# A change to a kernel

A Trainium2 kernel in Tile. Each change is traced through the code before it is run; then its result is given, and at the end why.

## The inputs

From the reference program:

~~~python
D_MODEL = 1024
BATCH = 1
SEQ = 256
DEPTH = 2
GRID_W = 64
CTX_LEN = 256
N_MIXERS = 4
MIX_RET, MIX_NAT, MIX_POOL, MIX_SWA = 0, 1, 2, 3
N_RET = len(range(MIX_RET, DEPTH, N_MIXERS))
N_NAT = len(range(MIX_NAT, DEPTH, N_MIXERS))
N_POOL = len(range(MIX_POOL, DEPTH, N_MIXERS))
N_SWA = len(range(MIX_SWA, DEPTH, N_MIXERS))
EPS = 1e-6
NEG_INF = -1e30
ROPE_BASE = 10000.0
FFN_HIDDEN = 2816
RET_HEADS = 4
RET_QK_DIM = D_MODEL // RET_HEADS
RET_V_DIM = 2 * RET_QK_DIM
RET_CHUNK = 128
NAT_HEADS = 16
NAT_HEAD_DIM = D_MODEL // NAT_HEADS
NAT_KH = 8
NAT_KW = 16
POOL_WINDOWS = (2, 4, 8, 16)
POOL_GROUPS = len(POOL_WINDOWS)
POOL_GROUP_DIM = D_MODEL // POOL_GROUPS
SWA_Q_HEADS = 16
SWA_KV_HEADS = 4
SWA_HEAD_DIM = D_MODEL // SWA_Q_HEADS
SWA_WINDOW = 128
SWA_BLOCK = 128
RMS_EPS = 1e-6
Q_BLOCK = 128
NEG_INF_2 = -1e30
T5_BUCKETS = 32
T5_MAX_EXACT = T5_BUCKETS // 2
T5_MAX_DISTANCE = 1024
DIFF_HEADS = 4
DIFF_HEAD_DIM = 64
MOBA_HEADS = 4
MOBA_HEAD_DIM = 128
def setup_inputs(seed=0):
    out = dict(first_inputs(seed))
    for name, value in second_inputs(seed + 1).items():
        if name != "x":
            out[name + "_2"] = value
    return out
def setup_inputs(seed=0):
    import zlib
    import numpy as np
    out = dict(_drawn_inputs(seed))
    spreads = {}
    factors = {'norm_g': 3.723,
     'ret_gn_g': 8.0,
     'nat_rpb': 8.0,
     'mla_q_norm_2': 5.756,
     'mla_kv_norm_2': 2.858}
    for name, (base, spread) in spreads.items():
        noise = np.random.default_rng([zlib.crc32(name.encode()), seed]).standard_normal(out[name].shape)
        drawn = base * np.exp(spread * noise) if base else spread * noise
        out[name] = jnp.asarray(drawn.astype(out[name].dtype))
    for name, factor in factors.items():
        out[name] = (out[name] * factor).astype(out[name].dtype)
    return out
~~~

## The kernel

This version passes the check below. Parts that the changes do not touch are left out, as marked.

~~~python
import math
from contextlib import ExitStack
from functools import partial
from types import SimpleNamespace
import numpy as np
import concourse.bass as bass
from concourse import mybir
F32 = mybir.dt.float32
F32R = mybir.dt.float32r
BF = mybir.dt.bfloat16
I32 = mybir.dt.int32
AF = mybir.ActivationFunctionType
OP = mybir.AluOpType
AX = mybir.AxisListType
D = 1024
NK = 8
FH = 22
EPS = 1e-6
NEG = -1e30
NSLOT = 71
LAM_INIT = [0.8 - 0.6 * math.exp(-0.3 * l) for l in range(2)]
class _Nop:
    def __getattr__(self, name):
        return self
    def __call__(self, *a, **k):
        return self
    def __getitem__(self, i):
        return self
    def __iter__(self):
        return iter(())
NOP = _Nop()
class _Pinned:
    def __init__(self, tc, engine):
        self.tc, self.engine = tc, engine
    def __getattr__(self, name):
        f = getattr(self.engine, name)
        def g(*a, **k):
            return self.tc.keep_in_program_order(f(*a, **k))
        return g
class Pipe:
    def __init__(self):
        self.units = []
        self.pending = []
        self.spacing = 1
        self.credit = 1.0
    def add(self, stages):
        self.units.append(list(stages))
    def tick(self):
        if self.pending and self.credit >= 1 and self.pending[0][1]():
            self.add(self.pending.pop(0)[0])
            self.credit -= 1
        self.credit = min(self.credit + 1.0 / self.spacing, 1.5)
        for u in self.units:
            f = u.pop(0)
            if f:
                f()
        self.units = [u for u in self.units if u]
        return bool(self.units or self.pending)
class Prog:
    def __init__(self, nc, tc, ctx, io, plan):
        self.io = io
        self.tc = tc
        self.rec = plan is None
        self.plan = [] if plan is None else plan
        if self.rec:
            self.nc = self.pinned = NOP
        else:
            self.nc = nc
            self.pinned = SimpleNamespace(vector=_Pinned(tc, nc.vector), scalar=_Pinned(tc, nc.scalar),
                                          tensor=_Pinned(tc, nc.tensor), gpsimd=nc.gpsimd, sync=nc.sync)
            pool = lambda n, b, **k: ctx.enter_context(tc.tile_pool(name=n, bufs=b, **k))
            self.cpool = pool("const", 1)
            self.spool = pool("slots", 1)
            self.wst = pool("wst", 3)
            self.wsp = pool("wsp", 4)
            self.mst = pool("mst", 2)
            self.junkp = pool("junk", 1)
            self.sm = pool("small", 3)
            self.pp = pool("psum", 8, space=bass.MemoryType.PSUM)
            self.dpool = pool("dram", 1, space=bass.MemoryType.DRAM)
        self.free_slots = list(range(NSLOT))
        self.where = {}
        self.nget = self.ndma = self.nsplit = 0
        self.staged = {}
        self.ready = {}
        self.bg = []
        self.tail256 = False
        self.acc = self.acc_last = None
    def const(self, name, shape, dt=F32):
        if self.rec:
            return NOP
        return self.cpool.tile(shape, dt, name=name)
    def small(self, n, dt=F32):
        if self.rec:
            return NOP
        return self.sm.tile([128, n], dt, name=f"sm{n}")
    def psum(self):
        if self.rec:
            return NOP
        return self.pp.tile([128, 512], F32, name="ps")
    def slot(self, dt=F32):
        if self.rec:
            return NOP
        i = self.free_slots.pop(0)
        t = self.spool.tile([128, 512], dt, name=f"s{i}")
        self.where[id(t)] = (i, t)
        return t
    def rslot(self):
        return self.slot(F32R)
    def free(self, *ts):
        if self.rec:
            return
        for t in ts:
            i, _ = self.where.pop(id(t))
            self.free_slots.append(i)
    STAGE = 3
    SPLIT = 4
    def _dma_to(self, n):
        while self.ndma < min(n, len(self.plan)):
            ap, a, b, _ = self.plan[self.ndma]
            t = self.wst.tile([128, 1024], F32, name="wst")
            v = t[:, :a * b].rearrange("p (a b) -> p a b", a=a)
            self.nc.sync.dma_start(v, ap)
            self.staged[self.ndma] = v
            self.ndma += 1
    def ensure(self, n):
        if self.rec:
            return
        n = min(self.nget + n, len(self.plan))
        while self.nsplit < n:
            i = self.nsplit
            if self.plan[i][3]:
                if i > self.nget:
                    break
                self._dma_to(i + 1)
                self.ready[i] = self.staged.pop(i)
                self.nsplit += 1
                continue
            self._dma_to(i + 1)
            v = self.staged.pop(i)
            a, b = self.plan[i][1:3]
            h = self.wsp.tile([128, 1024], F32R, name="wh")
            l = self.wsp.tile([128, 1024], F32R, name="wl")
            h = h[:, :a * b].rearrange("p (a b) -> p a b", a=a)
            l = l[:, :a * b].rearrange("p (a b) -> p a b", a=a)
            self.nc.scalar.activation(h, v, AF.Copy)
            self.nc.vector.tensor_sub(l, v, h.bitcast(F32))
            self.ready[i] = (h, l)
            self.nsplit += 1
            self._dma_to(self.nsplit + self.STAGE)
    def get(self, ap, a, b, raw=False, ahead=2):
        if self.rec:
            self.plan.append((ap, a, b, raw))
            return (NOP, NOP)
        assert self.plan[self.nget][1:] == (a, b, raw), (self.nget, a, b)
        self.ensure(1 if raw else 1 + ahead)
        r = self.ready.pop(self.nget)
        self.nget += 1
        if self.bg and not raw and ahead:
            self.bg.pop(0)()
        return r
    def drain_bg(self):
        while self.bg:
            self.bg.pop(0)()
    def mm3(self, out, w, x, start, stop):
        mm = self.nc.tensor.matmul
        mm(out, w[0], x[0], start=start, stop=False)
        mm(out, w[0], x[1], start=False, stop=False)
        mm(out, w[1], x[0], start=False, stop=stop)
    def gemm(self, out, w, xs, k0=0, nk=None, first=True, last=True):
        nk = nk or len(xs)
        for i in range(nk):
            self.mm3(out, (w[0][:, i], w[1][:, i]), xs[k0 + i],
                     first and i == 0, last and i == nk - 1)
    def lead(self, src, halves, mm):
        for i, hv in enumerate(halves):
            src.stats(hv)
            src.bcast(hv)
            for k in range(NK):
                src.make(k, hv)
                if i + 1 < len(halves):
                    if k == 3:
                        src.stats(halves[i + 1])
# ... lines 184 to 187 left out
    def group(self, chunks, halves, src):
        accs = [self.psum() for _ in chunks]
        def mm(k, hv):
            _, a, b = hv
            hi, lo = src.x[k]
            for p, w in zip(accs, chunks):
                self.mm3(p[:, a:b], (w[0][:, k], w[1][:, k]), (hi[:, a:b], lo[:, a:b]), k == 0, k == NK - 1)
        self.lead(src, halves, mm)
        return src.x, accs
    def tail(self, halves, steps, src):
        for f in steps(halves[0]):
            f()
        s = steps(halves[1])
        for i, f in enumerate(s):
            f()
            if i == (0 if len(s) == 3 else 1):
                src.stats(halves[0])
            if i == (1 if len(s) == 3 else 2):
                src.bcast(halves[0])
                src.make(0, halves[0])
                src.make(1, halves[0])
    def split(self, hi, lo, src, scale=None):
        nc = self.nc
        if scale is None:
            nc.scalar.activation(hi, src, AF.Copy)
            nc.vector.tensor_sub(lo, src, hi.bitcast(F32))
        else:
            nc.scalar.activation(hi, src, AF.Copy, scale=scale)
            nc.vector.scalar_tensor_tensor(lo, src, scale, hi.bitcast(F32), op0=OP.mult, op1=OP.subtract)
    def st_add(self, src, a, b, last=False):
        nc = self.nc
        if self.acc is None:
            self.acc = self.slot()
            nc.scalar.activation(self.acc[:, a:b], src, AF.Square)
        else:
            sq = self.slot()
            nc.scalar.activation(sq[:, a:b], src, AF.Square)
            if last:
                self.acc_last = sq
            else:
                nc.vector.tensor_add(self.acc[:, a:b], self.acc[:, a:b], sq[:, a:b])
                self.free(sq)
    def pow_rstd(self, out, src, n, inv):
        self.nc.vector.tensor_scalar(out, src, inv, EPS, op0=OP.mult, op1=OP.add)
        self.nc.gpsimd.tensor_tensor(out, out, self.mhalf[:, :n], op=OP.pow)
    def st_rstd(self, a, b, last=True):
        nt = (b - a) // 128
        r = self.small(4)
        def sums(x):
            ps = self.psum()
            for t in range(nt):
                self.nc.tensor.matmul(ps[:, t:t + 1], x[:, a + t * 128:a + (t + 1) * 128], self.ones[:, :1],
                                      start=True, stop=True)
            return ps[:, :nt]
        if self.acc_last is None:
# ... lines 243 to 249 left out
        if last:
            self.free(*[x for x in (self.acc, self.acc_last) if x is not None])
            self.acc = self.acc_last = None
        return r
    def bcast(self, r, nt):
        rb = self.psum()
        for t in range(nt):
            self.nc.tensor.matmul(rb[:, t * 128:(t + 1) * 128], r[:, t:t + 1].to_broadcast([128, 128]),
                                  self.ident, start=True, stop=True)
        return rb
    def ada(self, l, j, halves):
        prog, nc = self, self.nc
        T = halves[-1][2]
        class Src:
            def __init__(self):
                self.x = [None] * NK
                self.r, self.rb, self.done = {}, {}, set()
                self.tiles = []
            def stats(self, hv):
                v, a, b = hv
                if v not in self.r:
                    self.r[v] = prog.st_rstd(a, b, b == T)
            def bcast(self, hv):
                v, a, b = hv
                if v not in self.rb:
                    self.rb[v] = prog.bcast(self.r[v], (b - a) // 128)
            def make(self, k, hv):
                v, a, b = hv
                if (k, v) in self.done:
                    return
                self.done.add((k, v))
                if self.x[k] is None:
                    self.x[k] = prog.rslot(), prog.rslot()
                    self.tiles.extend(self.x[k])
                    self.x[k] = tuple(t[:, :T] for t in self.x[k])
                hi, lo = self.x[k]
                u = prog.slot()
                gs, sh = prog.mp(l, j, 1, k, v), prog.mp(l, j, 0, k, v)
                nc.vector.scalar_tensor_tensor(u[:, a:b], prog.h[k][:, a:b], gs, self.rb[v][:, :b - a],
                                               op0=OP.mult, op1=OP.mult)
                nc.scalar.activation(hi[:, a:b], u[:, a:b], AF.Identity, bias=sh)
                nc.vector.scalar_tensor_tensor(lo[:, a:b], u[:, a:b], sh, hi.bitcast(F32)[:, a:b],
                                               op0=OP.add, op1=OP.subtract)
                prog.free(u)
        return Src()
    def mp(self, l, j, kind, k, v):
        return self.P[l][:, 3 * j + kind, k, v:v + 1]
    def mod_tiles(self, l, group):
        j = group // 3
        nv = 2 if l == 0 or group in (0, 1, 2, 3, 4) else 1
        out = [(l, group, k, nv) for k in range(NK)]
        return out
    def queue_mod(self, groups):
        if self.rec:
            return
        tiles = [x for l, g in groups for x in self.mod_tiles(l, g)]
        state = {"next": 0, "st": {}}
        def dma(n):
            while state["next"] < min(n, len(tiles)):
                l, g, k, nv = tiles[state["next"]]
                t = self.mst.tile([128, 1024], F32, name="mst")
                self.nc.sync.dma_start(t, self.io["wm"][l, g * NK + k])
                state["st"][state["next"]] = t
                state["next"] += 1
        def one(i):
            def f():
                dma(i + 2)
                l, g, k, nv = tiles[i]
                t = state["st"].pop(i)
                for v in range(nv):
                    junk = self.junkp.tile([128, 1024], BF, name="junk")
                    self.pinned.vector.scalar_tensor_tensor(
                        junk, t, 1.0, self.sb[:, v], op0=OP.mult, op1=OP.mult,
                        accum_out=self.P[l][:, g, k, v:v + 1])
                if k == NK - 1:
                    self.mod_params(l, g, nv)
            return f
        self.bg += [one(i) for i in range(len(tiles))]
    def mod_params(self, l, g, nv):
        nc = self.nc
        p = self.P[l][:, g, :, :nv]
        nc.vector.tensor_add(p, p, self.bm[:, l, g, :].unsqueeze(2).to_broadcast([128, NK, nv]))
        j, kind = divmod(g, 3)
        if kind == 1:
            nc.vector.scalar_tensor_tensor(p, p, 1.0, self.ng[:, l, j, :].unsqueeze(2).to_broadcast([128, NK, nv]),
                                           op0=OP.add, op1=OP.mult)
        elif kind == 2 and j != 1:
            nc.vector.tensor_scalar(p, p, 0.5, None, op0=OP.mult)
    def ffn(self, l, f, j, halves, src, nxt, hook=None):
        nc, io = self.nc, self.io
        T = halves[-1][2]
        G = []
# ... lines 342 to 361 left out
        for m in range(2, FH):
# ... lines 363 to 368 left out
            evac(*ab)
            if T == 256 and m in hook:
                hook[m]()
        self.free(*src.tiles)
        parts = ((0, 8), (8, 8), (16, 6))
        for m in range(NK - 1 if T == 512 else NK):
# ... lines 375 to 378 left out
            if m == NK - 1:
                self.ensure(3)
            self.residual(l, j, m, p, halves, True)
            if m == 1 and hook and T == 512:
                hook()
            if m >= 1 and T == 256:
                src = src2 = nxt() if m == 1 else src2
                for k in range(m + 1):
                    src.make(k)
        if T == 512:
# ... lines 389 to 391 left out
            def steps(hv):
                _, a, b = hv
                g = [(t[0][:, a:b], t[1][:, a:b]) for t in G]
                def step(w, k0, n):
                    def fn():
                        self.gemm(p[:, a:b], w, g, k0, n, k0 == 0, k0 == 16)
                        if k0 == 16:
                            self.residual(l, j, m, p, [hv], True)
                    return fn
                return [step(w, k0, n) for w, (k0, n) in zip(ws, parts)]
            src = nxt()
            self.tail(halves, steps, src)
            self.ensure(1)
        if T == 512:
            self.free(*[t for g in G for t in g])
# ... lines 407 to 409 left out
    def residual(self, l, j, m, p, halves, stats):
        for v, a, b in halves:
            self.nc.vector.scalar_tensor_tensor(self.h[m][:, a:b], p[:, a:b], self.mp(l, j, 2, m, v),
                                                self.h[m][:, a:b], op0=OP.mult, op1=OP.add)
        if stats:
            a, b = halves[0][1], halves[-1][2]
            self.st_add(self.h[m][:, a:b], a, b, m == NK - 1 and b - a == 256 and self.tail256)
    def ret_tables(self):
        nc, io = self.pinned, self.io
        d, z, s, t = (self.small(8) for _ in range(4)) if not self.rec else (NOP,) * 4
        lg = self.const("lg", [128, 8])
        w = [self.const(f"lgw{i}", [128, 8]) for i in range(5)]
# ... lines 422 to 443 left out
        for h in range(4):
            f, b = slice(h, h + 1), slice(4 + h, 5 + h)
            row = []
            for jt in range(2):
                x = dif[:, jt * 256:jt * 256 + 256]
# ... lines 449 to 455 left out
                self.free(u)
                row.append(tab)
            tabs.append(row)
        self.free(dif)
        self.tabs = tabs
    def ret(self, l, j, src, nxt):
        nc, io = self.nc, self.io
        HV = [(0, 0, 256), (1, 256, 512)]
# ... lines 464 to 469 left out
        H = [dict() for _ in range(4)]
# ... lines 471 to 488 left out
        def qk(h):
# ... lines 490 to 493 left out
            else:
                ps = []
                for i in range(2):
# ... lines 497 to 500 left out
                    if i == 0:
                        H[h]["q"] = rope(ps[0], ps[1], 1.0)
            if "q" not in H[h]:
                H[h]["q"] = rope(ps[0], ps[1], 1.0)
            H[h]["k"] = rope(ps[2], ps[3], 1.0 / 16)
        def tokmajor(i, h):
            ps = [self.psum() for _ in range(4)]
            for c in range(4):
                w = self.get(io["rvg"][i, h, :, 2 * c:2 * c + 2], 2, 512)
                for n in range(2):
                    k = 2 * c + n
                    for t in range(4):
                        x = xs[k] if not self.rec else (NOP, NOP)
                        ts = slice(t * 128, t * 128 + 128)
                        self.mm3(ps[t], (x[0][:, ts], x[1][:, ts]), (w[0][:, n], w[1][:, n]), k == 0, k == NK - 1)
            return ps
        def v(h):
            H[h]["v"] = []
            for p in tokmajor(0, h):
                hi, lo = self.rslot(), self.rslot()
                self.split(hi, lo, p)
                H[h]["v"].append((hi, lo))
        def g(h):
            H[h]["g"] = []
            for p in tokmajor(1, h):
                t = self.slot()
                nc.scalar.activation(t, p, AF.Silu)
                H[h]["g"].append(t)
        def scores(h):
            H[h]["a"] = []
            for jt in range(4):
# ... lines 532 to 534 left out
                for d in range(2):
                    kk, qq = H[h]["k"][d], H[h]["q"][d]
                    self.mm3(p[:, :n], (kk[0][:, js], kk[1][:, js]), (qq[0][:, :n], qq[1][:, :n]), d == 0, d == 1)
                tab = tabs[h][jt % 2] if not self.rec else NOP
                s, hi, lo = self.slot(), self.rslot(), self.rslot()
                nc.vector.tensor_mul(s[:, :n], p[:, :n], tab[:, 256:] if jt < 2 else tab)
# ... lines 541 to 545 left out
        def o(h):
# ... lines 547 to 550 left out
            for it in range(4):
                p = self.psum()
                jts = range(4) if it < 2 else (2, 3)
                for n, jt in enumerate(jts):
                    A, V = H[h]["a"][jt], H[h]["v"][jt]
# ... lines 556 to 569 left out
        def tr(h):
            H[h]["yT"] = []
            for d in range(4):
                p = self.psum()
                for it in range(4):
                    nc.tensor.transpose(p[:, it * 128:it * 128 + 128], H[h]["y"][it][:, d * 128:d * 128 + 128],
                                        self.ident)
                hi, lo = self.rslot(), self.rslot()
                self.split(hi, lo, p, gn[:, 4 * h + d:4 * h + d + 1])
                H[h]["yT"].append((hi, lo))
            self.free(*H[h]["y"])
        nsrc = []
        def out(h):
            def part(w, m, hv, stats):
                a, b = hv[0][1], hv[-1][2]
                n = m % 2
                p = self.psum()
                self.gemm(p[:, a:b], (w[0][:, 4 * n:4 * n + 4], w[1][:, 4 * n:4 * n + 4]),
                          [(t[0][:, a:b], t[1][:, a:b]) for t in H[h]["yT"]])
                self.residual(l, j, m, p, hv, stats)
# ... lines 590 to 617 left out
    def nat(self, l, j, src, nxt):
        nc, io = self.nc, self.io
        LC = [(0, 0, 256), (1, 256, 512)]
# ... lines 621 to 624 left out
        V = [[] for _ in range(4)]
        def vout(n, ps):
            for t in range(4):
                hi, lo = self.rslot(), self.rslot()
                self.split(hi, lo, ps[t])
                V[t].append((hi, lo))
        def vmm(ps, t, k, w, i):
            ts = slice(t * 128, t * 128 + 128)
            self.mm3(ps[t], (xs[k][0][:, ts], xs[k][1][:, ts]), (w[0][:, i], w[1][:, i]), k == 0, k == NK - 1)
        ps = [self.psum() for _ in range(4)]
        ws = [self.get(io["nv"][0, :, 2 * c:2 * c + 2], 2, 512, ahead=0) for c in range(4)]
        def mm(k, hv):
            for t in (0, 1) if hv[0] == 0 else (2, 3):
                vmm(ps, t, k, ws[k // 2], k % 2)
# ... lines 639 to 649 left out
        def proj_k(p):
            w = self.get(io["nqk"][1, p], NK, 128)
            a = self.psum()
            self.gemm(a, w, xs)
            hi, lo = self.rslot(), self.rslot()
            self.split(hi, lo, a)
            Kt[p] = (hi, lo)
        def proj_q(p):
            w = self.get(io["nqk"][0, p], NK, 128)
            a = self.psum()
            self.gemm(a[:, :256], w, [(x[0][:, :256], x[1][:, :256]) for x in xs])
            Q[p] = [self.rslot(), self.rslot()]
            for i, t in enumerate(Q[p]):
                r, z = slice(64 * i, 64 * i + 64), slice(64 - 64 * i, 128 - 64 * i)
                nc.gpsimd.memset(t.bitcast(F32)[z], 0.0)
                self.split(t[r, :256], t[r, 256:], a[r, :256], 0.125)
# ... lines 666 to 735 left out
        def wo(k):
            for a, w in zip(acc, ws):
                self.mm3(a[:, :256], (w[0][:, k], w[1][:, k]), (O[k][:, :256], O[k][:, 256:]), k == 0, k == NK - 1)
# ... lines 739 to 752 left out
        L = [(0, 0, 256)]
# ... lines 754 to 764 left out
    def prep2(self):
# ... lines 766 to 774 left out
        rv = self.dpool.tile([8, 384], F32, name="rv") if not self.rec else NOP
# ... lines 776 to 803 left out
        MAGIC = 12582912.0
# ... lines 805 to 845 left out
    def prep2_bias(self):
        nc = self.pinned
        anti, rows = self.bias_rows
        self.bias = []
        for i, u in enumerate(rows):
            t, ps = self.slot(), self.psum()
            nc.tensor.matmul(ps, anti[:, :128], u, start=True, stop=True)
            nc.vector.tensor_copy(t, ps)
            self.free(u)
            self.bias += [t[:, :256], t[:, 256:]]
        self.free(anti)
        self.bias += [self.tri[:, :256]] * 8 if not self.rec else [NOP] * 8
    def pair(self):
        t = self.rslot()
        self.pairs.append(t)
        return t[:, :256], t[:, 256:]
# ... lines 862 to 868 left out
            def stats(self, hv):
                pass
            bcast = stats
            def make(self, k, hv):
                hsrc(k)
                g = prog.n2[:, l, n, k:k + 1]
                hi, lo = self.x[k] = prog.pair()
                h = prog.h[k][:, :256]
                nc.scalar.activation(hi, h, AF.Copy, scale=g)
                nc.vector.scalar_tensor_tensor(lo, h, g, hi.bitcast(F32), op0=OP.mult, op1=OP.subtract)
                prog.st_add(h, 0, 256)
            def rstd(self):
                return prog.st_rstd(0, 256)
            def settle(self):
                pass
# ... lines 884 to 890 left out
            def stats(self, hv):
                pass
# ... lines 893 to 922 left out
            def settle(self):
                rb = prog.bcast(self.r1, 2)
                for k in range(NK):
                    h = prog.h[k][:, :256]
                    nc.vector.scalar_tensor_tensor(h, h, prog.fg[:, k:k + 1], rb[:, :256], op0=OP.mult, op1=OP.mult)
        return Src()
    def rms_rows(self, r):
        rb = self.bcast(r, 2)
        t = self.slot()
        self.nc.scalar.activation(t[:, :256], rb[:, :256], AF.Copy)
        return t
    def post(self, l, n, Y):
        nc = self.nc
        r = self.st_rstd(0, 256)
        rb = self.bcast(r, 2)
        def src(k):
            y = Y[k // 2][:, 256 * (k % 2):256 * (k % 2) + 256] if not self.rec else NOP
            nc.vector.scalar_tensor_tensor(y, y, self.n2[:, l, n, k:k + 1], rb[:, :256], op0=OP.mult, op1=OP.mult)
            nc.vector.tensor_add(self.h[k][:, :256], self.h[k][:, :256], y)
            if k == NK - 1:
                self.free(*Y)
        return src
    def block2(self, l, src):
# ... lines 946 to 951 left out
        QK = {}
        def fm(m):
            w = self.get(io["w2"][l, m], NK, 128)
            p = self.psum()
            self.gemm(p[:, :256], w, xs)
            return p
        def scaled(p, s):
            nc.vector.tensor_mul(s[:, :256], p[:, :256], rb[:, :256])
        def qk(name, m):
            qk_out(name, fm(m))
# ... lines 962 to 1049 left out
        def mla_k():
            w = self.get(io["ukn"][l], 8, 128)
            x, e = QK["ckv"], QK["kpe"]
            for h in range(8):
                p = self.psum()
                self.mm3(p[:, :256], (w[0][:, h], w[1][:, h]), (x[:, :256], x[:, 256:]), True, False)
                nc.tensor.matmul(p[:, :256], self.mx, e[:, :256], start=False, stop=False)
                nc.tensor.matmul(p[:, :256], self.mx, e[:, 256:], start=False, stop=True)
                t = self.rslot()
                self.split(t[:, :256], t[:, 256:], p[:, :256])
                QK[f"mk{h}"] = t
# ... lines 1061 to 1073 left out
        BR = {}
# ... lines 1075 to 1088 left out
        def transposed(s):
            p = self.psum()
            tr = nc.tensor.transpose
            tr(p[:, 0:128], s[:, 0:128], self.ident)
            tr(p[:, 128:256], s[:, 128:256], self.ident)
            tr(p[:, 384:512], s[:, 256:384], self.ident)
            hi, lo = self.rslot(), self.rslot()
            for a, b in ((0, 256), (384, 512)):
                self.split(hi[:, a:b], lo[:, a:b], p[:, a:b])
            for t in (hi, lo):
                nc.gpsimd.memset(t.bitcast(F32)[:, 256:384], 0.0)
            return hi, lo
        def scores(q, k):
            p = self.psum()
            for qt in range(2):
                a = qt * 128
                self.mm3(p[:, qt * 256:qt * 256 + 256], (q[:, a:a + 128], q[:, 256 + a:384 + a]),
                         (k[:, :256], k[:, 256:]), True, True)
            return p
        def pv(out, v, c, t):
            for kt in range(2):
                vv = v[kt] if not self.rec else (NOP, NOP)
                q = slice(256 * kt, 256 * kt + 256)
                self.mm3(out, (vv[0][:, c], vv[1][:, c]), (t[0][:, q], t[1][:, q]), kt == 0, kt == 1)
        def diff(h):
            u = {}
            def S():
# ... lines 1116 to 1120 left out
                (s1, m1), (s2, m2) = o
                if self.rec:
                    q = []
                nc.vector.tensor_scalar(m2[:, 6:8], m2[:, 4:6], self.neglam[:, l:l + 1], None, op0=OP.mult)
# ... lines 1125 to 1130 left out
            def T():
                u["t"] = transposed(u["s"])
                self.free(u["s"])
            def V():
                p = self.psum()
                pv(p[:, :256], QK["dv"], slice(h * 128, h * 128 + 128), u["t"])
                self.free(*u["t"])
                o, sq = self.slot(), self.slot()
                nc.scalar.activation(o[:, :256], p[:, :256], AF.Copy)
                nc.scalar.activation(sq[:, :256], p[:, :256], AF.Square)
                u["o"], u["sq"] = o, sq
            def N():
                p = self.psum()
                for t in range(2):
                    nc.tensor.matmul(p[:, t:t + 1], u["sq"][:, 128 * t:128 * t + 128], self.ones[:, :1],
                                     start=True, stop=True)
                u["r"] = self.small(4)
                self.pow_rstd(u["r"][:, :2], p[:, :2], 2, 1.0 / 128)
                self.free(u["sq"])
            def B():
                p = self.bcast(u["r"], 2)
                o = u["o"]
                nc.vector.scalar_tensor_tensor(o[:, :256], o[:, :256], self.sv[:, l, 0:1], p[:, :256],
                                               op0=OP.mult, op1=OP.mult)
                t = self.rslot()
                self.split(t[:, :256], t[:, 256:], o[:, :256])
                self.free(o)
                BR[0, h] = t
            return [S, None, T, None, V, None, N, None, B]
        def norm_p(s, sm):
            for i, (a, b) in enumerate(((0, 128), (128, 384))):
                nc.vector.tensor_scalar(s[:, a:b], s[:, a:b], sm[:, 4 + i:5 + i], None, op0=OP.mult)
        def moba(h):
            u = {}
            def S():
                q, k = QK[f"bq{h}"], QK[f"bk{h}"]
                p = scores(q, k)
                s, sm = softmax(p, self.bias[4 + h], 128 ** -0.5, 1.0)
                norm_p(s, sm)
                self.free(q, k)
                u["s"] = s
            def T():
                u["t"] = transposed(u["s"])
                self.free(u["s"])
            def V():
                p = self.psum()
                pv(p[:, :256], QK["bv"], slice(h * 128, h * 128 + 128), u["t"])
                self.free(*u["t"])
                t = self.rslot()
                self.split(t[:, :256], t[:, 256:], p[:, :256])
                BR[1, h] = t
# ... lines 1182 to 1185 left out
            def S():
                q, k = QK[f"mq{h}"], QK[f"mk{h}"]
                p = scores(q, k)
                s, sm = softmax(p, self.bias[8 + h], 1.0, 96 ** -0.5)
                norm_p(s, sm)
                self.free(q, k)
                u["s"] = s
            def T():
                u["t"] = transposed(u["s"])
                self.free(u["s"])
            def V():
                i, pr = h % 2, h // 2
                if i == 0:
                    hold[pr] = self.psum()
                pv(hold[pr][:, 256 * i:256 * i + 256], QK["mv"], slice(pr * 128, pr * 128 + 128), u["t"])
                self.free(*u["t"])
                if i:
                    t = self.rslot()
                    for n in range(2):
                        rr = slice(64 * n, 64 * n + 64)
                        self.split(t[rr, :256], t[rr, 256:], hold[pr][rr, 256 * n:256 * n + 256])
                    BR[2, pr] = t
            return [S, None, T, None, V]
        GT = []
        def gate(i):
            p = fm(20 + i)
            s = self.slot() if i % 2 == 0 else GT[-1]
            if i % 2 == 0:
                GT.append(s)
            o = s[:, 256 * (i % 2):256 * (i % 2) + 256] if not self.rec else NOP
            nc.vector.tensor_mul(o, p[:, :256], rb[:, :256])
            nc.scalar.activation(o, o, AF.Tanh, scale=0.5)
        pipe = Pipe()
        def do(f, *args):
            f(*args)
            pipe.tick()
# ... lines 1222 to 1229 left out
        units += [(mla, h, "mv", f"mk{h}") for h in range(8)] + [(moba, h, "bv", f"bk{h}") for h in range(4)]
        pipe.pending = [(f(h), (lambda a=a, b=b: a in QK and b in QK)) for f, h, a, b in units]
        pipe.spacing = 2.5
        tok("dv", 0, pipe.tick)
# ... lines 1234 to 1249 left out
        M = []
        for mp in range(4):
# ... lines 1252 to 1259 left out
            for b in range(3):
                g = GT[b * 4 + mp] if not self.rec else NOP
                nc.vector.scalar_tensor_tensor(g, g, 1.0, ps[b], op0=OP.add, op1=OP.mult)
            g = [GT[b * 4 + mp] if not self.rec else NOP for b in range(3)]
            nc.vector.tensor_add(g[0], g[0], g[1])
            nc.vector.tensor_add(g[0], g[0], g[2])
# ... lines 1266 to 1272 left out
        Y = self.outs(io["wo2"][l], [(0, 8)], M)
        self.free(*[x for mp in range(4) for x in QK[f"m{mp}"]])
        return self.xplain(l, 2, self.post(l, 1, Y))
    def outs(self, W, parts, X):
        nc = self.nc
        Y = []
        for m in range(NK):
            p = self.psum()
            for i, (k0, n) in enumerate(parts):
                w = self.get(W[m, :, k0:k0 + n], n, 128)
                self.gemm(p[:, :256], w, X, k0, n, i == 0, i == len(parts) - 1)
            if m == NK - 1:
                self.ensure(3)
            if m % 2 == 0:
                Y.append(self.slot())
            y = Y[-1][:, 256 * (m % 2):256 * (m % 2) + 256]
            nc.scalar.activation(y, p[:, :256], AF.Copy)
            self.st_add(p[:, :256], 0, 256, m == NK - 1)
        return Y
    def mlp2(self, l, src):
# ... lines 1293 to 1298 left out
        def evac(p):
            v, t = self.slot(), self.rslot()
            nc.vector.scalar_tensor_tensor(v[:, :256], p[:, :256], 0.0, rb[:, :256], op0=OP.max, op1=OP.mult)
            nc.scalar.activation(t[:, :256], v[:, :256], AF.Square)
            nc.gpsimd.tensor_mul(v[:, 256:], v[:, :256], v[:, :256])
            nc.vector.tensor_sub(t[:, 256:], v[:, 256:], t.bitcast(F32)[:, :256])
            self.free(v)
            ut.append(t)
            U.append((t[:, :256], t[:, 256:]))
# ... lines 1308 to 1317 left out
        Y = self.outs(io["wdn"][l], [(k, 8) for k in (0, 8, 16, 24)], U)
        self.free(*ut)
        return self.xplain(l + 1, 0, self.post(l, 3, Y))
    def start(self):
        nc, io = self.nc, self.io
        c = self.const
        cr = [self.slot() for _ in range(4)]
        for i in range(4):
            nc.sync.dma_start(cr[i][:1, :], io["cb"][:, i // 2, 512 * (i % 2):512 * (i % 2) + 512])
        sp = c("sp", [128, NK, 2])
        nc.sync.dma_start(sp, io["cp"])
        self.ident = c("ident", [128, 128])
        self.ones = c("ones", [128, 2])
        self.mhalf = c("mhalf", [128, 8])
        nc.vector.memset(self.ones, 1.0)
        nc.vector.memset(self.mhalf, -0.5)
        self.h = [self.slot() for _ in range(NK)]
        for k in range(NK):
            nc.sync.dma_start(self.h[k], io["hx"][:, k])
        nc.scalar.activation(sp, sp, AF.Silu)
        self.sb = c("sb", [128, 2, 1024])
        for v in range(2):
            for i in range(2):
                ps = self.psum()
                nc.tensor.matmul(ps, self.ones[:1, :1].to_broadcast([1, 128]), cr[2 * v + i][:1, :],
                                 start=True, stop=True)
                nc.scalar.activation(self.sb[:, v, 512 * i:512 * i + 512], ps, AF.Silu)
        self.free(*cr)
        self.P = [c(f"P{l}", [128, 9, NK, 2]) for l in range(2)]
        self.queue_mod([(0, 1)])
        row = [self.slot(), self.slot()]
        for n in range(2):
            ps = self.psum()
            for q in range(4):
                w = self.get(io["wms"][n, :, 2 * q:2 * q + 2], 2, 512, raw=True)
                for i in range(2):
                    k = 2 * q + i
                    nc.tensor.matmul(ps[:2, :], sp[:, k], w[:, i], start=k == 0, stop=k == NK - 1) \
                        if not self.rec else None
                if n or q:
                    if self.bg:
                        self.bg.pop(0)()
                if n == 0 and q == 1:
                    nc.gpsimd.dma_start(self.ident, io["ident"])
                    self.ng = c("ng", [128, 2, 3, NK])
                    nc.gpsimd.dma_start(self.ng, io["ng"])
                    self.bm = c("bm", [128, 2, 9, NK])
                    nc.gpsimd.dma_start(self.bm, io["bm"])
            nc.scalar.activation(row[n][:2, :], ps[:2, :], AF.Copy)
        if not self.rec:
            self._dma_to(9)
        self.drain_bg()
        for k in range(NK):
            self.st_add(self.h[k], 0, 512)
        pt = self.psum()
        for k in range(NK):
            nc.tensor.matmul(pt[:, 2 * k:2 * k + 2], row[k // 4][:2, (k % 4) * 128:(k % 4 + 1) * 128],
                             self.ident[:2, :2], start=True, stop=True)
        nc.vector.tensor_copy(self.P[0][:, 0].rearrange("p a b -> p (a b)"), pt[:, :16])
        self.mod_params(0, 0, 2)
        self.free(*row)
    def run(self, stop=None):
        nc, io = self.nc, self.io
        LC = [(0, 0, 256), (1, 256, 512)]
        L = [(0, 0, 256)]
        self.start()
        self.queue_mod([(0, g) for g in (2, 3, 4, 5, 6, 7, 8)])
        ada = lambda l, j, hv: (lambda: self.ada(l, j, hv))
        src = ada(0, 0, LC)()
        src = self.ffn(0, 0, 0, LC, src, ada(0, 1, LC), self.ret_tables)
        if stop == "ffn0":
            return self.dump()
        self.drain_bg()
        self.queue_mod([(1, g) for g in (0, 1, 2, 3, 4, 5, 6, 7, 8)])
        src = self.ret(0, 1, src, ada(0, 2, LC))
        if stop == "ret":
            return self.dump()
        src = self.ffn(0, 1, 2, LC, src, ada(1, 0, LC))
        if stop == "ffn1":
            return self.dump()
        src = self.ffn(1, 0, 0, LC, src, ada(1, 1, LC))
        if stop == "ffn2":
            return self.dump()
        self.drain_bg()
        self.tail256 = True
        src = self.nat(1, 1, src, ada(1, 2, L))
        if stop == "nat":
            return self.dump()
        src = self.ffn(1, 1, 2, L, src, self.first_src, {4: self.prep2, 16: self.prep2_bias})
        if stop == "ffn3":
            return self.dump()
        nl = 1 if stop == "s0" else 2
        for l in range(nl):
            src = self.mlp2(l, self.block2(l, src))
        for k in range(NK):
            src.h(k)
            nc.sync.dma_start(io["out"][:, k], self.h[k][:, :256])
    def dump(self):
        self.drain_bg()
        if not self.rec:
            for k in range(NK):
                self.nc.sync.dma_start(self.io["out"][:, k], self.h[k])
def layout(inputs):
    f = lambda a: np.ascontiguousarray(a)
    g = {k: np.asarray(v) for k, v in inputs.items()}
    o = {}
    h = np.concatenate([g["x"][0], g["ctx"][0]], 0)
    o["hx"] = f(h.T.reshape(NK, 128, 512).transpose(1, 0, 2))
    c2 = np.stack([g["c"][0], g["c_ctx"]])
    o["cb"] = f(c2[None])
    o["cp"] = f(c2.reshape(2, NK, 128).transpose(2, 1, 0))
    o["anti"] = np.ascontiguousarray(np.eye(128, dtype=np.float32)[::-1])
    o["ident"] = np.eye(128, dtype=np.float32)
    o["ng"] = f(g["norm_g"].reshape(2, 3, NK, 128).transpose(3, 0, 1, 2))
    o["bm"] = f(g["b_mod"].reshape(2, 9, NK, 128).transpose(3, 0, 1, 2))
    wm = g["w_mod"]
    o["wms"] = f(wm[0][:, :1024].reshape(NK, 128, 2, 512).transpose(2, 1, 0, 3))
    o["wm"] = f(wm.transpose(0, 2, 1).reshape(2, 72, 128, 1024))
    col = lambda w, nk: w.reshape(w.shape[:-2] + (nk, 128, w.shape[-1] // 128, 128))
    tiles = lambda w, nk: f(np.moveaxis(col(w, nk), (-4, -3, -2, -1), (-2, -3, -4, -1)))
    o["win"] = tiles(g["ffn_w_in"], NK)
    o["wout"] = tiles(g["ffn_w_out"], FH)
    w = tiles(g["ret_w_in"][0][:, :2048], NK)
    o["rqk"] = w.reshape(2, 8, 128, NK, 128)
    w = g["ret_w_in"][0][:, 2048:].reshape(NK, 128, 2, 4, 512)
    o["rvg"] = f(w.transpose(2, 3, 1, 0, 4))
    w = g["ret_w_out"][0].reshape(4, 4, 128, 4, 2, 128)
    o["rwo"] = f(w.transpose(0, 3, 2, 4, 1, 5).reshape(4, 4, 128, 8, 128))
    o["gn"] = f(g["ret_gn_g"][0].reshape(16, 128).T)
    o["dec"] = f(np.concatenate([g["ret_decay_f"][0], g["ret_decay_b"][0]])[None])
    i = np.arange(256, dtype=np.float32)
    o["dif"] = f((i[None, :] - i[:, None]).reshape(2, 128, 256).transpose(1, 0, 2))
    inv = np.float32(10000.0) ** (-np.arange(0, 256, 2, dtype=np.float32) / np.float32(256))
    ang = (inv[:, None] * i[None, :]).astype(np.float32).astype(np.float64)
    o["rope"] = f(np.stack([np.cos(ang), np.sin(ang)], 1).astype(np.float32))
    w = g["nat_w_qkv"][0]
    o["nqk"] = tiles(w[:, :2048], NK).reshape(2, 8, 128, NK, 128)
    o["nv"] = f(w[:, 2048:].reshape(NK, 128, 2, 512).transpose(2, 1, 0, 3))
    o["nwo"] = tiles(g["nat_w_o"][0], NK)
    c0 = np.clip(np.arange(64) - 8, 0, 48)
    cc = np.arange(64)
# ... lines 1459 to 1463 left out
    b = np.where(inw[None, None, :, None, :], b, np.float32(0))
    o["rpb"] = f(b.reshape(16, 128, 384))
    o["natmask"] = f(np.concatenate([m, m], 0))
    o["relb"] = g["rel_bias_2"]
# ... lines 1468 to 1475 left out
    o["tri"] = f(np.where(k > 128 + q, NEG, 0.0).astype(np.float32))
    o["pos"] = f(g["positions_2"]).astype(np.int32, copy=False).reshape(1, 256)
    iv = (10000.0 ** (-np.arange(16, dtype=np.float32) * np.float32(2.0) / np.float32(32))).astype(np.float32)
    rc = np.zeros((128, 4), np.float32)
    rc[64:, 0] = np.tile(iv, 4)
# ... lines 1481 to 1484 left out
    o["ropecol"] = rc
    o["lam"] = f(g["diff_lambda_2"].reshape(1, 512))
    cv = lambda a: a.reshape(2, NK, 128).transpose(2, 0, 1)
    o["n2"] = f(np.stack([cv(g[n + "_2"]) for n in
                          ("norm_mix_pre", "norm_mix_post", "norm_mlp_pre", "norm_mlp_post")], 2))
    o["fg"] = f(g["final_norm_g"].reshape(NK, 128).T)
    o["sv"] = f(np.concatenate([g["diff_subln_2"][None], g["mla_q_norm_2"].reshape(2, 2, 128).transpose(1, 0, 2),
                                g["mla_kv_norm_2"][None]], 0).transpose(2, 1, 0))
    m = np.arange(128)
# ... lines 1494 to 1498 left out
    fm = np.concatenate([w[..., 3072:3456], kt, w[..., 0:1024], w[..., 1536:2560], w[..., 3488:]], -1)
    o["w2"] = tiles(fm, NK)
    v = np.stack([w[..., 1024:1536], w[..., 2560:3072]], 1)
    o["w2v"] = f(v.reshape(2, 2, NK, 128, 512).transpose(0, 1, 3, 2, 4))
    uq = g["mla_w_uq_2"].reshape(2, 256, 8, 96)
    uq = np.concatenate([uq, uq[..., 80:96], uq[..., 64:80]], -1)
    o["uq"] = f(uq.reshape(2, 2, 128, 8, 128).transpose(0, 2, 3, 1, 4).reshape(2, 128, 16, 128))
    kv = g["mla_w_ukv_2"].reshape(2, 128, 8, 128)
    o["ukn"] = f(np.concatenate([kv[..., :64], np.zeros_like(kv[..., 64:])], -1))
    o["ukv"] = f(kv[..., 64:].reshape(2, 128, 1, 512))
    w = g["w_branch_2"].reshape(2, 3, 4, 128, 4, 2, 128)
    o["wbr"] = f(w.transpose(0, 1, 4, 3, 5, 2, 6).reshape(2, 3, 4, 128, 8, 128))
    o["wo2"] = tiles(g["w_out_2"], NK)
    o["wup"] = tiles(g["w_up_2"], NK)
    o["wdn"] = tiles(g["w_down_2"], 32)
    return o
def build(nc, tc, ctx, io, stop=None):
    p = Prog(nc, tc, ctx, io, None)
    p.run(stop)
    q = Prog(nc, tc, ctx, io, p.plan)
    q.run(stop)
def kernel(**inputs):
# ... lines 1521 to 1525 left out
    for name, a in layout(inputs).items():
        arrays["in_" + name] = a
        io[name] = nc.dram_tensor("in_" + name, a.shape, mybir.dt.from_np(a.dtype), kind="ExternalInput").ap()
    io["out"] = nc.dram_tensor("out_0", (128, NK, 256), F32, kind="ExternalOutput").ap()
# ... lines 1530 to 1532 left out
    got = np.asarray(r.results[0]["out_0"])
    return np.ascontiguousarray(got.transpose(2, 1, 0).reshape(1, 256, 1024))
~~~

## The check

Each version is built for the chip and then run in the instruction-level simulator with its race detector on. The run must end, and the outputs must be finite and agree with the reference within bounds. A version can fail by a data race, a semaphore race, a deadlock, NaN or inf, wrong values, a read of memory that it has not written, or a refusal by the build. The simulator fills memory that was never written with NaN and refuses most reads of bytes that still belong to an earlier tile. Tile gives a tile its slot at its first write; tiles of one tag take their slots in the order in which the code first writes them, while other ready work may be reordered; a deadlock over slots is found when the kernel is built. The race detector takes semaphore waits and drains, with what follows from them, as order. Queue order serves between TensorE's matmuls and transposes, except in the row-tile case below; on another engine it does not order a compute instruction's write after an earlier compute instruction's read, whatever the distance. It also counts as data races, when nothing orders them, two engines on one PSUM bank and 32-partition quadrant, reads included; two matmuls from different row tiles of one tiling mode into one bank and quadrant; and two Pool instructions in which different Q7 cores both read or both write the same 16 partitions, the cores being counted from each operand's start partition. A wait on an engine's compute instruction covers its earlier compute instructions. Most reads of SBUF or PSUM bytes last written under another tensor's name are refused, padding included.

## Change 1, to the kernel above

~~~diff
--- before.py
+++ after.py
@@ -85,6 +85,7 @@
         self.ready = {}
         self.bg = []
         self.tail256 = False
+        self.pool_lo = (14, 15)
         self.acc = self.acc_last = None
     def const(self, name, shape, dt=F32):
         if self.rec:
@@ -144,7 +145,7 @@
             h = h[:, :a * b].rearrange("p (a b) -> p a b", a=a)
             l = l[:, :a * b].rearrange("p (a b) -> p a b", a=a)
             self.nc.scalar.activation(h, v, AF.Copy)
-            self.nc.vector.tensor_sub(l, v, h.bitcast(F32))
+            (self.nc.gpsimd if i in self.pool_lo else self.nc.vector).tensor_sub(l, v, h.bitcast(F32))
             self.ready[i] = (h, l)
             self.nsplit += 1
             self._dma_to(self.nsplit + self.STAGE)
@@ -299,10 +300,10 @@
         nv = 2 if l == 0 or group in (0, 1, 2, 3, 4) else 1
         out = [(l, group, k, nv) for k in range(NK)]
         return out
-    def queue_mod(self, groups):
+    def queue_mod(self, groups, skip=0):
         if self.rec:
             return
-        tiles = [x for l, g in groups for x in self.mod_tiles(l, g)]
+        tiles = [x for l, g in groups for x in self.mod_tiles(l, g)][skip:]
         state = {"next": 0, "st": {}}
         def dma(n):
             while state["next"] < min(n, len(tiles)):
@@ -1344,9 +1345,10 @@
                 nc.scalar.activation(self.sb[:, v, 512 * i:512 * i + 512], ps, AF.Silu)
         self.free(*cr)
         self.P = [c(f"P{l}", [128, 9, NK, 2]) for l in range(2)]
-        self.queue_mod([(0, 1)])
-        row = [self.slot(), self.slot()]
-        for n in range(2):
+        self.queue_mod([(0, 1)], 4)
+        row = [self.slot() for _ in range(3)]
+        pt = self.psum()
+        for n in range(3):
             ps = self.psum()
             for q in range(4):
                 w = self.get(io["wms"][n, :, 2 * q:2 * q + 2], 2, 512, raw=True)
@@ -1354,27 +1356,27 @@
                     k = 2 * q + i
                     nc.tensor.matmul(ps[:2, :], sp[:, k], w[:, i], start=k == 0, stop=k == NK - 1) \
                         if not self.rec else None
-                if n or q:
-                    if self.bg:
-                        self.bg.pop(0)()
+                if (4 * n + q) % 3 == 2 and self.bg:
+                    self.bg.pop(0)()
                 if n == 0 and q == 1:
                     nc.gpsimd.dma_start(self.ident, io["ident"])
                     self.ng = c("ng", [128, 2, 3, NK])
                     nc.gpsimd.dma_start(self.ng, io["ng"])
                     self.bm = c("bm", [128, 2, 9, NK])
                     nc.gpsimd.dma_start(self.bm, io["bm"])
+                if n == 1 and q == 0:
+                    for k in range(NK):
+                        self.st_add(self.h[k], 0, 512)
             nc.scalar.activation(row[n][:2, :], ps[:2, :], AF.Copy)
-        if not self.rec:
-            self._dma_to(9)
+            for k in range(4):
+                o = 8 * n + 2 * k
+                nc.tensor.matmul(pt[:, o:o + 2], row[n][:2, k * 128:(k + 1) * 128], self.ident[:2, :2],
+                                 start=True, stop=True)
+        self.ensure(4)
+        nc.vector.tensor_copy(self.P[0][:, 0].rearrange("p a b -> p (a b)"), pt[:, :16])
+        nc.vector.tensor_copy(self.P[0][:, 1, :4].rearrange("p a b -> p (a b)"), pt[:, 16:24])
+        self.mod_params(0, 0, 2)
         self.drain_bg()
-        for k in range(NK):
-            self.st_add(self.h[k], 0, 512)
-        pt = self.psum()
-        for k in range(NK):
-            nc.tensor.matmul(pt[:, 2 * k:2 * k + 2], row[k // 4][:2, (k % 4) * 128:(k % 4 + 1) * 128],
-                             self.ident[:2, :2], start=True, stop=True)
-        nc.vector.tensor_copy(self.P[0][:, 0].rearrange("p a b -> p (a b)"), pt[:, :16])
-        self.mod_params(0, 0, 2)
         self.free(*row)
     def run(self, stop=None):
         nc, io = self.nc, self.io
@@ -1431,7 +1433,7 @@
     o["ng"] = f(g["norm_g"].reshape(2, 3, NK, 128).transpose(3, 0, 1, 2))
     o["bm"] = f(g["b_mod"].reshape(2, 9, NK, 128).transpose(3, 0, 1, 2))
     wm = g["w_mod"]
-    o["wms"] = f(wm[0][:, :1024].reshape(NK, 128, 2, 512).transpose(2, 1, 0, 3))
+    o["wms"] = f(wm[0][:, :1536].reshape(NK, 128, 3, 512).transpose(2, 1, 0, 3))
     o["wm"] = f(wm.transpose(0, 2, 1).reshape(2, 72, 128, 1024))
     col = lambda w, nk: w.reshape(w.shape[:-2] + (nk, 128, w.shape[-1] // 128, 128))
     tiles = lambda w, nk: f(np.moveaxis(col(w, nk), (-4, -3, -2, -1), (-2, -3, -4, -1)))
~~~

### Trace

1. The diff, hunk by hunk.
 - `Prog.__init__`: new tuple `self.pool_lo = (14, 15)`.
 - `ensure`: for plan indices 14 and 15 the low part `l` (tag `wl`) is computed by `gpsimd` instead of `vector`, from `v` (tag `wst`) and `h` (tag `wh`).
 - `queue_mod`: a `skip` argument drops the first tiles of the list.
 - `start`, first part: `queue_mod([(0, 1)], 4)`; three `row` slots; `pt` taken before the loop; `n` runs over 3.
 - `start`, loop: the background pop is conditioned on `(4 * n + q) % 3 == 2`; the `st_add` calls move to `n == 1, q == 0`; each `n` ends with four small matmuls into `pt`.
 - `start`, end: `_dma_to(9)` becomes `ensure(4)`; two copies from `pt` into `P[0]`; `mod_params(0, 0, 2)`; then `drain_bg()`.
 - `layout`: `wms` has three blocks of 512 columns.

2. Shapes of the new input. `wm[0][:, :1536].reshape(NK, 128, 3, 512).transpose(2, 1, 0, 3)` gives (3, 128, 8, 512). `io["wms"][n, :, 2 * q:2 * q + 2]` for n = 2, q = 3 is a [128, 2, 512] block, inside the array. Columns 1024 to 1535 of `w_mod` are group 1, k = 0..3, so these four k tiles now come from the matmul path, and `skip` = 4 removes them from the other path. The split of work is consistent.

3. Plan indices. Raw gets number 3 × 4 = 12, indices 0..11, so the next weights are 12 onward, and 14 and 15 are split weights. Is the Pool operand legal? `v`, `h.bitcast(F32)` and `l` are all SBUF tiles of 128 partitions starting at partition 0, so every Q7 core works on its own 16 partitions, and no PSUM is touched. The Trainium skill's GPSIMD page bars only PSUM for that engine. The `h` it reads is written by `self.nc.scalar.activation(h, v, AF.Copy)` one line before, under the same tile. No fault there.

4. Do the pools hold `ensure(4)`? At that point `nget` = 12, `nsplit` = 12, n = 16. Trip i = 12: `_dma_to(13)`, split, `_dma_to(16)` stages 13, 14, 15. Trip i = 13: split, `_dma_to(17)` stages 16. Last trip i = 15: split, `_dma_to(19)` stages 16, 17, 18. Tag `wst` has 3 buffers; each newly staged tile replaces one whose split is already written in the code. Tags `wh` and `wl` have 4 buffers each, and four tiles of each are made. That fits exactly. The later gets lie in the omitted part of `ffn`, so whether they ask for a fifth before the first is consumed is not judged here.

5. The `pt` matmuls. `row[n][:2, 128 columns]` as the stationary operand and `ident[:2, :2]` give a [128, 2] result: column v holds the value for variant v. Offsets `o = 8 * n + 2 * k`: n = 0 gives 0..7, n = 1 gives 8..15, n = 2 gives 16..23. All stay inside the 512 columns, and nothing accumulates across them, so clearing the written-bits by `start=True` does no harm. `ident` is loaded at n = 0, q = 1, ahead of the first use after q = 3. `P[0][:, 0]` flattened takes 16 columns, and `P[0][:, 1, :4]` takes 8. The addresses are right.

6. `st_add` at n = 1, q = 0 reads `self.h[k]`, loaded by DMA before the loop; the slots needed are `acc` and one `sq` at a time next to eight `h` and three `row`, far below 71. This closes.

7. Now the background queue. `queue_mod([(0, 1)], 4)` leaves four closures, for k = 4, 5, 6, 7, with nv = 2. A raw get does not pop any, because of `if self.bg and not raw and ahead`. The loop pops where `(4 * n + q) % 3 == 2`:
 - 4n + q = 2 (n = 0, q = 2): k = 4.
 - 4n + q = 5 (n = 1, q = 1): k = 5.
 - 4n + q = 8 (n = 2, q = 0): k = 6.
 - 4n + q = 11 (n = 2, q = 3): k = 7.
 All four are gone inside the loop, so the later `drain_bg()` has nothing to do.

8. What does the k = 7 closure do? After its two accumulations it meets `if k == NK - 1:` and calls `self.mod_params(l, g, nv)` with l = 0, g = 1, nv = 2. That forms `p = self.P[l][:, g, :, :nv]`, all eight k, and issues `nc.vector.tensor_add(p, p, ...)`, then the `kind == 1` line with `self.ng`.

9. Question: who has written `P[0][:, 1, 0:4]` by then? The skipped closures would have written it through `accum_out`, but they no longer exist. The only other writer is `nc.vector.tensor_copy(self.P[0][:, 1, :4]...)`, which stands after the loop and after `ensure(4)`. In the code the add at n = 2, q = 3 comes first. The tile `P0` is a fresh constant in a pool with one buffer and its own name, and nothing before writes those 8 columns: the closures for k = 4..6 write only their own columns. Could reordering rescue it? No: the later copy overwrites bytes that the add reads and writes, so dependency tracking holds the copy behind `mod_params`. The read of 8 unwritten fp32 columns on 128 partitions happens on every schedule.

10. Consequence. The add reads memory that the simulator has filled with NaN in those columns. The copy then replaces them by the raw matmul values, which never receive `bm`, the `+ 1` or `norm_g`. So even a run that let the read pass would use wrong scales for k = 0..3 in the first `ada` of layer 0.

11. The other order, `mod_params(0, 0, 2)`, follows the copy of `P[0][:, 0]` and is sound, as all 16 columns come from n = 0 and n = 1.

12. Weighing. The Pool subtraction, the slot counts and the `pt` layout close. The fault of steps 7 to 9 is certain: the last background closure finishes group 1 before its first half exists. The first thing met is the read of never-written bytes of `P0`; wrong scales would follow later. The forecast is a failure by a read of unwritten memory.

Verdict before the run: it reads memory that it has not written, or goes out of bounds (chance of passing: 3 in 100).

### Result

The version read memory that it had not written, or went out of bounds.

~~~text
RuntimeError: Attempt to read data for sbuf tensor P0_126 (id: 23) accessed memory that's partially uninitialized
~~~

## Trying a fix

Steps 8 and 9 found this fault: the message's `P0_126` is the `P0` tile, whose group 1 columns k = 0..3 `mod_params` reads too early. The k = 7 closure has to run after the copy of `pt[:, 16:24]`; holding it back for the existing `drain_bg()` supplies that.

~~~diff
--- before.py
+++ after.py
@@ -1357,5 +1357,5 @@
                     nc.tensor.matmul(ps[:2, :], sp[:, k], w[:, i], start=k == 0, stop=k == NK - 1) \
                         if not self.rec else None
-                if (4 * n + q) % 3 == 2 and self.bg:
+                if (4 * n + q) % 3 == 2 and len(self.bg) > 1:
                     self.bg.pop(0)()
                 if n == 0 and q == 1:
~~~

Three closures, k = 4..6, still leave inside the loop; the k = 7 closure stays for `drain_bg()`, after the copy of `pt[:, 16:24]`, so `mod_params(0, 1, 2)` finds all eight k written. Its `mst` tile was already fetched by the k = 5 closure, so no slot is added. What remains is a second fault that the first hid: the Pool subtractions into F32R tiles. That looks unlikely. Chance of passing: 88 in 100.

The patched version passed the check.

The pass confirms that the group finish standing before the copy of its first half was the fault; the patch cures it and keeps the hunks, `ensure(4)` and the Pool subtractions included. Not run on a chip. It gives up the pop at 11, so the k = 7 products leave the loop. The forecast's "already fetched by the k = 5 closure" is false: k = 6, with `dma(4)`, fetches it. Its fifth `wh` tile guessed at left-out lines.

## Why change 1 failed

The deciding rule, that unwritten bytes may as a rule not be read, is the checker's; the order comes from the code. Before the change all eight closures were queued, so `accum_out` had written every column before k = 7 finished the group. A chip would be harmed (not run): the late copy leaves 8 columns of raw products, without `bm`, the added 1.0 and `ng`, for the first `ada`.

The trace in hindsight. The forecast was right, by the true cause; step 9 decided it, after step 7's count of pops.

Step 4 is false in "Last trip i = 15: split, `_dma_to(19)` stages 16, 17, 18": 16 was staged at i = 13 and 17 at i = 14, so that trip stages 18 alone. Its "each newly staged tile replaces one whose split is already written in the code" is false too: with 3 buffers, tiles 12, 13 and 14 take the place of raw tiles 9, 10 and 11, which are never split; it is their matmuls that are already written. Step 3 is false in "bars only PSUM": the Trainium skill's GPSIMD page also has the exact integer add rejected on 64-bit tiles and asks for a wait between Q7 cores that share data; neither touches this subtraction.

Step 3's "14 and 15 are split weights" and step 4's later gets rest on left-out lines. The patched version passed with `ensure(4)` and the Pool subtractions in place, so no slot deadlock lay behind the first fault. Step 10's wrong scales were not run.

To carry over. When part of an accumulated group is moved to another producer, find the step that finishes the whole group and check that every writer, the new one included, comes before it in code order; recount when queued closures pop, the last one above all.
